# A change to a kernel

A Trainium2 kernel in Tile. Each change is traced through the code before it is run; then its result is given, and at the end why.

## The inputs

From the reference program:

~~~python
D_MODEL = 1024
BATCH = 1
SEQ = 512
DEPTH = 2
DEC_BATCH = 1
DEC_SEQ = 64
PAST_LEN = 512
CHUNK = 64
Q_BLOCK = 128
N_AB_LAYERS = (DEPTH + 1) // 2
N_SB_LAYERS = DEPTH // 2
N_SUB = 3
DN_HEADS = 8
DN_DK = 64
DN_DV = 64
DN_WIDTH = DN_HEADS * DN_DK
DN_CONV = 4
SC_WIDTH = D_MODEL // 2
SC_CONV = 3
AB_PROJ = 3 * DN_WIDTH + DN_HEADS * DN_DV + 2 * DN_HEADS + 3 * SC_WIDTH
AB_OUT = DN_HEADS * DN_DV + SC_WIDTH
SB_HEADS = 16
SB_DH = D_MODEL // SB_HEADS
SB_WIDTH = SB_HEADS * SB_DH
D_FF = 2816
NORM_EPS = 1e-6
kernel_name = 'hybrid_gdn_shortconv_stickbreak_stream_step'
~~~

The reference program's inputs, by name, type and shape:

~~~text
x_prompt: float32 [1, 512, 1024]
x_sample: float32 [1, 64, 1024]
c_prompt: float32 [1, 1024]
c_sample: float32 [1, 1024]
state_delta: float32 [1, 1, 8, 64, 64]
state_qkv_conv: float32 [1, 1, 3, 1536]
state_sconv: float32 [1, 1, 2, 512]
cache_k: float32 [1, 1, 16, 512, 64]
cache_v: float32 [1, 1, 16, 512, 64]
norm_g: float32 [2, 3, 1024]
ada_w: float32 [2, 1024, 9216]
ada_b: float32 [2, 9216]
ff_w_in: float32 [2, 2, 1024, 5632]
ff_w_out: float32 [2, 2, 2816, 1024]
ab_w_in: float32 [1, 1024, 3600]
ab_conv_qkv: float32 [1, 4, 1536]
dn_A_log: float32 [1, 8]
dn_dt_bias: float32 [1, 8]
dn_norm_g: float32 [1, 64]
sc_conv: float32 [1, 3, 512]
ab_w_out: float32 [1, 1024, 1024]
sb_w_qkv: float32 [1, 1024, 3072]
sb_w_out: float32 [1, 1024, 1024]
final_g: float32 [1024]
~~~

## The kernel

This version passes the check below. Parts that the changes do not touch are left out, as marked.

~~~python
from contextlib import ExitStack
import concourse.bass as bass
import concourse.tile as tile
from concourse import mybir
from concourse._compat import with_exitstack
import concourse._compat as _compat
def _warn_once_fixed(msg, *args, **kwargs):
    kwargs.pop("level", None)
    pass
_compat.warn_once_per_call_stack = _warn_once_fixed
_compat.log.warn_once_per_call_stack = _warn_once_fixed
try:
# ... lines 13 to 21 left out
OP = mybir.AluOpType
AX = mybir.AxisListType
P = 128
NT = 576
NPR = 512
HALF = ((0, 288), (288, 576))
GROUPS = (((0, 288, 0),), ((288, 512, 0), (512, 576, 1)))
D = 1024
# ... lines 30 to 47 stand in the diff
    for i in range(4):
        col[f"q{i}"] = i * P
        col[f"k{i}"] = 512 + i * P
        col[f"v{i}"] = 1024 + i * P
        col[f"z{i}"] = 1536 + i * P
        col[f"B{i}"] = 2064 + i * P
# ... lines 54 to 70 stand in the diff
        ("C1", "x1"), ("k3", "q3"), ("v3", "z3"), ("C2", "x2"), ("B1", "B2"), ("C3", "x3"), ("B3",)]
# ... lines 72 to 77 stand in the diff
        self.w, self.r, self.base, self.ring = {}, {}, {}, {}
    @staticmethod
    def region(ap):
        v = ap.ap
        if str(ap.space) == bass.MemoryType.DRAM:
            return 0, 1 << 40
        lo = ap.offset % v[0][0]
        return lo, lo + sum(abs(s) * (n - 1) for s, n in v[1:]) + 1
    @staticmethod
    def size(ap):
        n = 1
        for _, c in ap.ap[1:]:
# ... lines 90 to 94 left out
    def ready(self, *aps):
        return max(self._end(self.w, ap) for ap in aps)
    def alloc(self, key, bufs, name):
        ring = self.ring.setdefault(key, [])
        if len(ring) >= bufs:
            old = ring.pop(0)
            ends = [e for t in (self.w, self.r) for _, _, e in t.pop(old, ())]
            self.base[name] = max(ends, default=0.0)
        ring.append(name)
    def issue(self, eng, outs, ins, cost):
# ... lines 105 to 107 left out
        for ap in outs:
# ... lines 109 to 111 left out
        self.mark(outs, ins, end)
        return end
    def mark(self, outs, ins, end):
        for table, aps in ((self.w, outs), (self.r, ins)):
            for ap in aps:
# ... lines 117 to 119 left out
                rows.append((lo, hi, end))
class Eng:
    def __init__(self, model, name, eng):
        self.m, self.name, self.eng = model, name, eng
    def __getattr__(self, op):
        real = getattr(self.eng, op)
        def call(*args, **kw):
# ... lines 127 to 130 left out
            outs = [out] + ([kw["accum_out"]] if "accum_out" in kw else [])
# ... lines 132 to 136 left out
        ps = any(str(x.space) == bass.MemoryType.PSUM for x in ins + [out])
# ... lines 138 to 160 left out
class Ring:
    def __init__(self, model, pool, bufs=1):
        self.m, self.pool, self.bufs = model, pool, bufs
    def tile(self, shape, dt, name, bufs=None):
        kw = {"bufs": bufs} if bufs else {}
        t = self.pool.tile(shape, dt, name=name, **kw)
        self.m.alloc((id(self), name), bufs or self.bufs, t.tensor.name)
        return t
class Sched:
# ... lines 170 to 174 left out
    def clock(self):
        return self.m.t["PE"]
    def spawn(self, gen, at=0.0):
        t = [at, gen, False]
        self.tasks.append(t)
        return t
# ... lines 181 to 188 left out
    def tick(self):
        if self.running:
            return
        while True:
            due = [t for t in self.tasks if t[0] <= self.clock]
            if not due:
                return
            self._step(due[0])
    def finish(self, t):
        self.until(lambda: t[2])
    def until(self, done):
        while not done():
            u = min(self.tasks, key=lambda v: v[0])
            if u[0] > self.clock:
# ... lines 203 to 205 left out
def encoder_step(ctx: ExitStack, tc: tile.TileContext, a, o):
    nc = tc.nc
    M = Model()
    S = Sched(M)
    pairs = plan()
    grans, offs, off = [], {}, 0
    for i, pr in enumerate(pairs):
# ... lines 213 to 219 stand in the diff
    psum = Ring(M, ctx.enter_context(tc.tile_pool(name="psum", bufs=4, space=bass.MemoryType.PSUM)), 4)
    dram = Ring(M, ctx.enter_context(tc.tile_pool(name="dram", bufs=2, space=bass.MemoryType.DRAM)), 2)
    ctx.enter_context(tc.manual_schedule())
    V, A, G, T = (Eng(M, n, e) for n, e in (("DVE", nc.vector), ("ACT", nc.scalar), ("POOL", nc.gpsimd),
                                            ("PE", nc.tensor)))
    def dma(out, in_, eng="SP"):
        (nc.sync if eng == "SP" else nc.scalar).dma_start(out, in_)
        outs, ins = ([x] if hasattr(x.tensor, "bufs") else [] for x in (out, in_))
        ap = (outs or ins)[0]
        start = M.issue(eng, outs, ins, 60.0)
        M.t["DMA"] = max(M.t["DMA"], start + 1300.0) + 4.0 * ap.ap[0][1] * Model.size(ap) / 300.0
        M.mark(outs, ins, M.t["DMA"] + 700.0)
    NSM = a["small"].shape[1]
    x = base.tile([P, 8, NT], F32, name="x")
    small = base.tile([P, NSM], F32, name="small")
    cm = base.tile([P, 6, P], F32, name="cm")
    XH = base.tile([P, 8, NT], F32R, name="XH")
    XL = base.tile([P, 8, NT], F32R, name="XL")
    mod = base.tile([P, 2, 9, 8, 2], F32, name="mod")
    ones = base.tile([P, P], F32, name="ones")
    V.memset(ones, 1.0)
    dma(small, a["small"])
    ident, Ule, Lgt, Ulb, Lgb, vis = (cm[:, i, :] for i in range(6))
    sm = {}
    c0 = 0
    for n, sh in SMALL:
        k = 1
        for d in sh:
            k *= d
        v = small[:, c0:c0 + k]
        if len(sh) == 2:
            v = v.rearrange("p (a b) -> p a b", b=sh[1])
        if len(sh) == 3:
            v = v.rearrange("p (a b c) -> p a b c", b=sh[1], c=sh[2])
        sm[n] = v
        c0 += k
# ... lines 256 to 316 stand in the diff
        d = 3.17e-7
        for c1, c2 in ((0.703952253 * 2.38924456, -0.703952253), (1.5 * (1 + d), -0.5 * (1 + d))):
            V.tensor_mul(t, y, y)
# ... lines 320 to 326 stand in the diff
            A.activation(acc[half], x[:, 0, t0:t1], AF.Square)
            return
# ... lines 329 to 359 stand in the diff
        for c0, c1, g in GROUPS[half]:
            V.scalar_tensor_tensor(x[:, m, c0:c1], ps[:, c0 - t0:c1 - t0], mod[:, l, s * 3 + 2, m, g:g + 1],
                                   x[:, m, c0:c1], op0=OP.mult, op1=OP.add)
    aw = {}
    def ada_dma(pool, todo):
        if todo:
            l, n = todo.pop(0)
            aw[l, n] = pool.tile([P, D], F32, name="aw", bufs=3)
            dma(aw[l, n], a["ada"][l, n])
    def ada_tile(pool, cb, l, j, kt):
        w = aw.pop((l, j * 8 + kt))
        for g in range(2):
            jk = pool.tile([P, D], BF, name="jk")
            V.scalar_tensor_tensor(jk, w, 1.0, cb[:, g, :], op0=OP.mult, op1=OP.mult,
                                   accum_out=mod[:, l, j, kt, g:g + 1])
    def ada_end(l, j):
        m = mod[:, l, j]
        b = sm["ada_b"][:, l, j * 8:(j + 1) * 8].unsqueeze(2).to_broadcast([P, 8, 2])
        V.tensor_add(m, m, b)
        s, kind = divmod(j, 3)
        if kind == 1:
            gn = sm["norm_g"][:, l * 3 + s].unsqueeze(2).to_broadcast([P, 8, 2])
            V.scalar_tensor_tensor(m, m, 1.0, gn, op0=OP.add, op1=OP.mult)
        if kind == 2 and s != 1:
            V.tensor_scalar(m, m, 0.5, None, op0=OP.mult)
    hold = [False]
    def ada_task(pool, cb, todo, every):
        ahead = [(l, j * 8 + kt) for l, j in todo for kt in range(8)]
        ada_dma(pool, ahead)
        ada_dma(pool, ahead)
        yield S.clock + every
        for l, j in todo:
            for kt in range(8):
                while hold[0]:
                    yield S.clock + 1000.0
                ada_dma(pool, ahead)
                ada_tile(pool, cb, l, j, kt)
                yield max(S.clock + every, M.t["DVE"] - 1000.0)
            ada_end(l, j)
    def ada_cond(pool):
        cb = pool.tile([P, 2, D], F32, name="cb")
        dma(cb, bass.AP(tensor=a["c"].tensor, offset=a["c"].offset, ap=[[0, P], [D, 2], [1, D]]))
        A.activation(cb, cb, AF.Silu)
# ... lines 403 to 437 stand in the diff
                        A.activation(gate[half], ps, AF.Silu)
                    else:
                        h = pool.tile([P, 288], F32, name="hm", bufs=2)
# ... lines 441 to 456 stand in the diff
        sy = pool.tile([P, 8, NT], F32, name="sy")
        gh = pool.tile([P, 5, 8], F32R, name="gh")
        gl = pool.tile([P, 5, 8], F32R, name="gl")
        LgtR = pool.tile([P, P], F32R, name="LgtR")
        LgbR = pool.tile([P, P], F32R, name="LgbR")
        A.activation(LgtR, Lgt, AF.Copy)
        A.activation(LgbR, Lgb, AF.Copy)
# ... lines 464 to 470 left out
        def ab_task(ab):
            yield M.ready(ab[:64, 0:NT])
            pt = psum.tile([P, 5, 64], F32, name="a")
            for u in range(5):
                c = u * P
                if u < 4:
                    T.transpose(pt[:, u, :], ab[:64, c:c + P], ident[:64, :64])
                else:
                    for h in range(2):
                        T.matmul(pt[h * 64:h * 64 + 64, u, :], ab[:64, c:c + 64], ident[:64, :64], start=True, stop=True)
            tmp = t2k(P, 320).rearrange("p (i u h) -> p i u h", i=8, u=5)
            sa, beta, na, e, s1, p2, q, g = (tmp[:, i] for i in range(8))
            dtb = sm["dt_bias"][:, None, :].to_broadcast([P, 5, 8])
            V.tensor_add(sa, pt[:, :, 0:8], dtb)
            A.activation(beta, pt[:, :, 32:40], AF.Sigmoid)
            yield S.clock
# ... lines 487 to 489 left out
            A.activation(xa, sm["A_log"], AF.Exp)
            V.tensor_scalar(s1, e, 2.0, None, op0=OP.add)
# ... lines 492 to 495 left out
            for k in (13, 11, 9, 7, 5, 3):
                V.scalar_tensor_tensor(q, q, 1.0 / k, p2, op0=OP.add, op1=OP.mult)
            V.scalar_tensor_tensor(q, q, 1.0, s1, op0=OP.add, op1=OP.mult)
            V.tensor_scalar(sa, sa, 0.0, None, op0=OP.max)
            V.scalar_tensor_tensor(q, q, 2.0, sa, op0=OP.mult, op1=OP.add)
# ... lines 501 to 526 left out
                G.tensor_copy(raw[:, 515:518], sm["sconv_qkv"][:, i])
# ... lines 528 to 569 left out
        def gdn_pair(p, kq, vt):
# ... lines 571 to 615 left out
            c1, c3, c4, c5, c6, neg = (sc[:, i] for i in range(6))
# ... lines 617 to 630 left out
            for h in range(2):
                yield M.ready(DM[h])
                for n0 in (0, 2):
# ... lines 634 to 638 left out
                    for i in range(2):
                        n = n0 + i
                        ci = 2 * n + h
# ... lines 642 to 747 left out
        def gdn_chunks(p):
            ktok, stok, nv, sc, nat, DM, PS = ST[p]
            c1, c3, c4, c5, c6, neg = (sc[:, i] for i in range(6))
# ... lines 751 to 768 left out
            for n in range(4):
                xr = pool.tile([P, 2, 64], F32, name="xr")
                cs = slice(n * P, (n + 1) * P)
                if n:
                    pa = psum.tile([P, 2, 64], F32, name="a")
                    T.matmul(pa, kq[:, 0, cs], Sb, start=True, stop=True)
                    for h in range(2):
                        ci = 2 * n + h
# ... lines 777 to 780 left out
                    for h in range(2):
                        ci = 2 * n + h
# ... lines 783 to 791 left out
                for h in range(2):
                    ci = 2 * n + h
# ... lines 794 to 813 left out
                for h in range(2):
                    ci = 2 * n + h
# ... lines 816 to 847 left out
            V.scalar_tensor_tensor(sy[:, p, 0:NPR], pt.rearrange("p n t -> p (n t)"), sm["dn_g"], sy[:, p, 0:NPR],
                                   op0=OP.mult, op1=OP.mult)
# ... lines 850 to 853 left out
            V.scalar_tensor_tensor(sy[:, p, NPR:NT], pt, sm["dn_g"], sy[:, p, NPR:NT], op0=OP.mult, op1=OP.mult)
        zdone = set()
        raws, conv_in = {}, {}
        def evac_for(names):
            def evac(g, half, ps):
                nm = names[g]
                t0, t1 = HALF[half]
                c, i = nm[0], nm[1:]
                if nm == "ab":
                    if half == 0:
                        prev["ab"] = pool.tile([P, RAW], F32, name="raw", bufs=4)
# ... lines 865 to 869 left out
                if c in "kqv":
# ... lines 871 to 882 left out
                    if half == 1:
                        raw = raws.pop(nm)
                        out = {"k": lambda: KQ[i][:, 0], "q": lambda: KQ[i][:, 1], "v": lambda: VT[i]}[c]()
                        G.tensor_copy(cst[:, ti, 0], raw[:, 512:515])
                        G.tensor_copy(cst[:, ti, 1], raw[:, 579:582])
                        conv(raw, out, sm["w_qkv"][:, ti], 4, CV)
                        A.activation(out, out, AF.Silu)
                        if c == "v":
                            if i == 0:
                                S.finish(prev["abt"])
                            S.spawn(gdn_pair(i, KQ[i], VT[i]))
                            if i % 2:
                                S.spawn(solve(i // 2))
                elif c == "z":
                    A.activation(sy[:, i, t0:t1], ps, AF.Silu)
                    if half == 1:
                        zdone.add(i)
                elif c == "B":
                    if half == 0:
                        bt = pool.tile([P, RAW], F32, name="raw", bufs=4)[:, :NT]
                        conv_in["B", i] = bt
                    A.activation(conv_in["B", i][:, t0:t1], ps, AF.Copy)
                    if half == 1:
                        V.tensor_mul(sy[:, 4 + i], sy[:, 4 + i], conv_in["B", i])
                elif c == "C":
                    if half == 0:
                        conv_in["C"] = pool.tile([P, RAW], F32, name="raw", bufs=4)[:, :NT].rearrange("p (h t) -> p h t", h=2)
                    A.activation(conv_in["C"][:, half], ps, AF.Copy)
                elif c == "x":
                    if half == 0:
                        conv_in["x"] = pool.tile([P, RAW], F32, name="raw", bufs=4)
                        G.memset(conv_in["x"][:, 0:2], 0.0)
                        G.tensor_copy(conv_in["x"][:, 514:516], sm["sconv_sc"][:, i])
                        V.tensor_mul(conv_in["x"][:, 2:290], ps, conv_in["C"][:, 0])
                    else:
                        cx = conv_in["x"]
                        V.tensor_mul(cx[:, 290:514], ps[:, 0:224], conv_in["C"][:, 1, 0:224])
                        V.tensor_mul(cx[:, 516:580], ps[:, 224:288], conv_in["C"][:, 1, 224:288])
                        G.tensor_copy(sst[:, i, 0], cx[:, 512:514])
                        G.tensor_copy(sst[:, i, 1], cx[:, 578:580])
                        conv(cx, sy[:, 4 + i, 0:512], sm["w_sc"][:, i], 3, 512)
                        conv(cx[:, 514:580], sy[:, 4 + i, 512:576], sm["w_sc"][:, i], 3, 64)
# ... lines 925 to 931 stand in the diff
            else:
                dense(evac_for(names))
        S.until(lambda: len(gdn_tasks) > 2 and gdn_tasks[2][2])
        dma(x, xd)
        for i in range(4, 8):
# ... lines 937 to 944 stand in the diff
            V.tensor_sub(XL[:, i], sy[:, i], XH[:, i].bitcast(F32))
# ... lines 946 to 952 stand in the diff
        qbL = pool.tile([P, 9, P], F32R, name="qbL")
        inv = pool.tile([P, 64], F32, name="inv")
        zf = pool.tile([P, 64], F32, name="zf")
        V.memset(zf, 0.0)
        for qb in (qbH, qbL):
            for h in range(2):
                r, c = slice(h * 64, h * 64 + 64), slice(64 - h * 64, 128 - h * 64)
                V.tensor_copy(qb[r, :, c], zf[r, None, :].to_broadcast([64, 9, 64]))
        visb = vis[:, 0:64]
        V.tensor_scalar(inv, visb, -1.0, 1.0, op0=OP.mult, op1=OP.add)
# ... lines 963 to 965 left out
        def att_pair(p, qf, kf, vf):
            yield M.ready(qf, kf, vf)
            ck = pool.tile([P, NPR], F32, name="ck")
            dma(ck, a["ck"][p])
            vc = pool.tile([P, 4, P], F32, name="vc")
            dma(vc, a["cv"][p])
            dma(o["k"][p], kf)
            dma(o["v"][p], vf)
            kH = pool.tile([P, NT], F32R, name="kH")
            kL = pool.tile([P, NT], F32R, name="kL")
            cH = pool.tile([P, NPR], F32R, name="cH")
            cL = pool.tile([P, NPR], F32R, name="cL")
            A.activation(kH, kf, AF.Copy)
            V.tensor_sub(kL, kf, kH.bitcast(F32))
            for r in hs:
                dH = qbH[r, :, r]
                A.activation(dH, qf[r].rearrange("p (b t) -> p b t", t=64), AF.Copy)
                V.tensor_sub(qbL[r, :, r], qf[r].rearrange("p (b t) -> p b t", t=64), dH.bitcast(F32))
            vt = pool.tile([P, 5, P], F32, name="vtk")
            pt = psum.tile([P, 4, P], F32, name="a")
            for n in range(4):
                T.transpose(pt[:, n, :], vf[:, n * P:(n + 1) * P], ident)
            A.activation(vt[:, 0:4], pt, AF.Copy)
            pt = psum.tile([P, P], F32, name="a")
            T.transpose(pt[:64], vf[:, NPR:NT], ident)
            V.tensor_copy(vt[:64, 4], pt[:64])
            A.activation(cH, ck, AF.Copy)
            V.tensor_sub(cL, ck, cH.bitcast(F32))
            yield M.ready(cL)
            wts, sgs = {}, {}
            def scores(i):
                N = 64 * (i + 1) if i < 8 else NT
# ... lines 998 to 1016 left out
            def transp(i):
                sg = sgs.pop(i)
                N = 64 * (i + 1) if i < 8 else NT
                if i == 0:
                    wts[0] = pool.tile([P, 2, 2, 256], F32, name="wt0")
                if i == 4:
                    wts[1] = pool.tile([P, 4, 2, 256], F32, name="wt1")
                if i == 8:
                    wts[2] = pool.tile([P, 5, P], F32, name="wt2")
                nj = N // P
# ... lines 1027 to 1040 left out
                else:
                    w = wts[2]
                    A.activation(w[:, 0:4], pt, AF.Copy)
                    V.tensor_copy(w[:64, 4], pl[:64])
            def pv(gi):
                po = psum.tile([P, 256], F32, name="a")
                w = wts.pop(gi)
                if gi < 2:
                    nj = 2 * gi + 2
                    for j in range(nj):
                        q0 = 128 if j == nj - 1 else 0
                        for h, r in enumerate(hs):
                            T.matmul(po[r, q0:], vt[:, j, r], w[:, j, h, q0:], start=j == 0, stop=j == nj - 1)
                    A.activation(so[:, p, gi * 256:gi * 256 + 256], po, AF.Copy)
                else:
                    for j in range(5):
                        for h, r in enumerate(hs):
# ... lines 1058 to 1061 left out
                    A.activation(so[:, p, NPR:NT], po[:, 0:64], AF.Copy)
            scores(0)
            yield M.ready(sgs[0])
            for i in range(9):
                if i < 8:
                    scores(i + 1)
                    yield M.ready(sgs[i])
                transp(i)
                if i in (3, 7, 8):
                    yield M.ready(wts[{3: 0, 7: 1, 8: 2}[i]])
                    pv({3: 0, 7: 1, 8: 2}[i])
                else:
                    yield S.clock + 300.0
        def evac_for(names):
            def evac(g, half, ps):
                nm = names[g]
                t0, t1 = HALF[half]
                c, i = nm[0], int(nm[1:])
                if half == 0:
                    qkv[nm] = pool.tile([P, NT], F32, name=c + "f", bufs=2)
                A.activation(qkv[nm][:, t0:t1], ps, AF.Copy)
                if c == "v" and half == 1:
                    if i:
                        S.finish(att_tasks[i - 1])
                    att_tasks.append(S.spawn(att_pair(i, qkv.pop(f"q{i}"), qkv.pop(f"k{i}"), qkv.pop(f"v{i}"))))
# ... lines 1087 to 1093 stand in the diff
        for gi, ks in enumerate(SBO):
            for i in ks:
                S.finish(att_tasks[i])
# ... lines 1097 to 1141 stand in the diff
        mp = Ring(M, mp)
        task = mixer0(mp, task, npool)
    with tc.tile_pool(name="ada", bufs=1) as ap, tc.tile_pool(name="ffn", bufs=1) as fp:
        ap, fp = Ring(M, ap), Ring(M, fp)
        cb = ada_cond(ap)
        at = S.spawn(ada_task(ap, cb, [(1, j) for j in range(9)], 8500.0))
        task = ffn(0, 2, fp, task, modulated(npool, 1, 0))
        task = ffn(1, 0, fp, task, modulated(npool, 1, 1))
        assert at[2]
    with tc.tile_pool(name="m1", bufs=1) as mp:
        mp = Ring(M, mp)
        task = mixer1(mp, task, npool)
    with tc.tile_pool(name="ffn", bufs=1) as fp:
        fp = Ring(M, fp)
        task = ffn(1, 2, fp, task, final)
# ... lines 1157 to 1163 stand in the diff
    from concourse import mybir as _mybir
    from concourse.bass_utils import run_bass_kernel_spmd as _run
    a = {k: _np.asarray(v) for k, v in inputs.items()}
    f32 = _np.float32
    cols = lambda v: v.reshape(-1, P).T
    src = {}
    for f in range(4):
        src["in", f] = a["ff_w_in"][f // 2, f % 2]
        src["out", f] = a["ff_w_out"][f // 2, f % 2]
    src["ab", 0] = a["ab_w_in"][0]
    src["abo", 0] = a["ab_w_out"][0]
    src["sb", 0] = a["sb_w_qkv"][0]
    src["sbo", 0] = a["sb_w_out"][0]
    wab = _np.zeros((D, P), f32)
    wab[:, 0:8] = a["ab_w_in"][0][:, 2048:2056]
# ... lines 1179 to 1188 stand in the diff
    ada = a["ada_w"].transpose(0, 2, 1).reshape(2, 72, P, D)
    bc = lambda v: _np.tile(v.reshape(1, -1), (P, 1))
    parts = {
        "ada_b": a["ada_b"].reshape(2 * 72, P).T,
        "norm_g": cols(a["norm_g"]),
        "final_g": cols(a["final_g"]),
        "w_qkv": a["ab_conv_qkv"][0].T.reshape(12, P, 4).transpose(1, 0, 2).reshape(P, -1),
        "w_sc": a["sc_conv"][0].T.reshape(4, P, 3).transpose(1, 0, 2).reshape(P, -1),
        "dn_g": _np.concatenate([a["dn_norm_g"][0], a["dn_norm_g"][0]]).reshape(P, 1),
# ... lines 1198 to 1203 stand in the diff
    i = _np.arange(P)
    r, c = i[:, None], i[None, :]
    same = (r // 64) == (c // 64)
    cm = _np.stack([r == c, r <= c, r > c, (r <= c) & same, (r > c) & same,
                    (c < r % 64) & (c < 64)], axis=1).astype(f32)
    ck = a["cache_k"][0, 0].transpose(0, 2, 1).reshape(8, P, 512)
    cv = a["cache_v"][0, 0].reshape(8, 2, 4, P, 64).transpose(0, 3, 2, 1, 4).reshape(8, P, 4, P)
# ... lines 1211 to 1216 stand in the diff
    outs = {"y": (P, 8, NT), "delta": (P, 2, 4, 64), "qkvconv": (P, 12, 2, 3), "sconv": (P, 4, 2, 2),
            "k": (8, P, NT), "v": (8, P, NT)}
    nc = _bacc.Bacc("TRN2", target_bir_lowering=False, num_devices=1)
    ia = {k: nc.dram_tensor(f"in_{k}", v.shape, _mybir.dt.from_np(v.dtype), kind="ExternalInput").ap()
          for k, v in arrays.items()}
    oa = {k: nc.dram_tensor(f"out_{k}", s, _mybir.dt.float32, kind="ExternalOutput").ap() for k, s in outs.items()}
    with tile.TileContext(nc) as tc:
        encoder_step(tc, ia, oa)
    res = _run(nc, [{f"in_{k}": v for k, v in arrays.items()}], core_ids=[0])
    got = {k: _np.asarray(res.results[0][f"out_{k}"]) for k in outs}
    y = got["y"].transpose(2, 1, 0).reshape(NT, D)
    delta = got["delta"].transpose(1, 2, 0, 3).reshape(2, 8, 64, 64)
    qc = got["qkvconv"].transpose(2, 3, 1, 0).reshape(2, 3, 1536)
    sc = got["sconv"].transpose(2, 3, 1, 0).reshape(2, 2, 512)
    kk = got["k"].reshape(16, 64, NT).transpose(0, 2, 1)
    vv = got["v"].reshape(16, 64, NT).transpose(0, 2, 1)
    t = _np.ascontiguousarray
# ... lines 1234 to 1238 left out
~~~

## The check

Each version is built for the chip and then run in the instruction-level simulator with its race detector on. The run must end, and the outputs must be finite and agree with the reference within bounds. A version can fail by a data race, a semaphore race, a deadlock, NaN or inf, wrong values, a read of memory that it has not written, or a refusal by the build. The simulator fills memory that was never written with NaN and refuses most reads of bytes that still belong to an earlier tile. Tile gives a tile its slot at its first write; tiles of one tag take their slots in the order in which the code first writes them, while other ready work may be reordered; a deadlock over slots is found when the kernel is built.

## Change 1, to the kernel above

~~~diff
--- before.py
+++ after.py
@@ -30,18 +30,22 @@
 FF = 2816
 CHUNKS = ((0, 8), (8, 8), (16, 6))
 EPS = 1e-6
+LOV = (2, 5)
 RAW = 582
 CV = 579
 SOFF = 515
 def plan():
     out = []
+    def two(tiles):
+        n = max(1, len(tiles) // 2)
+        out.append([tiles[:n], tiles[n:]] if len(tiles) > 1 else [tiles])
     def ffn(f):
         for j0, nj in CHUNKS:
             for j in range(j0, j0 + nj):
-                out.append([("in", f, tuple(range(8)), j * P), ("in", f, tuple(range(8)), FF + j * P)])
+                two([("in", f, tuple(range(8)), j * P), ("in", f, tuple(range(8)), FF + j * P)])
             ks = tuple(range(j0, j0 + nj))
-            for m in range(0, 8, 2):
-                out.append([("out", f, ks, m * P), ("out", f, ks, (m + 1) * P)])
+            for ms in outs(nj):
+                two([("out", f, ks, m * P) for m in ms])
     k8 = tuple(range(8))
     ffn(0)
     col = {"ab": "ab"}
@@ -54,17 +58,17 @@
         col[f"C{i}"] = 2576 + i * P
         col[f"x{i}"] = 3088 + i * P
     for pr in MIX0:
-        out.append([("ab", 0, k8, col[n]) for n in pr])
-    for ks in ((4, 5, 6, 7), (0, 1, 2, 3)):
-        for m in range(0, 8, 2):
-            out.append([("abo", 0, ks, m * P), ("abo", 0, ks, (m + 1) * P)])
+        two([("ab", 0, k8, col[n]) for n in pr])
+    for ks in ABO:
+        for ms in outs(len(ks)):
+            two([("abo", 0, ks, m * P) for m in ms])
     ffn(1)
     ffn(2)
     for pr in MIX1:
-        out.append([("sb", 0, k8, {"q": 0, "k": 1024, "v": 2048}[n[0]] + int(n[1:]) * P) for n in pr])
+        two([("sb", 0, k8, {"q": 0, "k": 1024, "v": 2048}[n[0]] + int(n[1:]) * P) for n in pr])
     for ks in SBO:
-        for m in range(0, 8, 2):
-            out.append([("sbo", 0, ks, m * P), ("sbo", 0, ks, (m + 1) * P)])
+        for ms in outs(len(ks)):
+            two([("sbo", 0, ks, m * P) for m in ms])
     ffn(3)
     return out
 MIX0 = [("ab", "k0"), ("q0", "v0"), ("k1", "q1"), ("v1", "z0"), ("C0", "x0"), ("k2", "q2"), ("v2", "z1"), ("B0", "z2"),
@@ -72,6 +76,12 @@
 _m1 = [f"{c}{i}" for i in range(8) for c in "qkv"]
 MIX1 = [(_m1[i], _m1[i + 1]) for i in range(0, 24, 2)]
 SBO = ((0, 1, 2, 3, 4, 5), (6, 7))
+ABO = ((4, 5, 6, 7), (0, 1, 2, 3))
+def blocks(gr):
+    return sum(len(t[2]) for t in gr)
+def outs(nk):
+    n = 2 if nk > 4 else (4 if nk > 2 else 8)
+    return [tuple(range(m, m + n)) for m in range(0, 8, n)]
 class Model:
     def __init__(self):
         self.t = {"PE": 0.0, "DVE": 0.0, "ACT": 0.0, "POOL": 0.0, "SP": 0.0, "DMA": 0.0}
@@ -213,7 +223,7 @@
         for g, gr in enumerate(pr):
             grans.append((i, g))
             offs[i, g] = off
-            off += P * len(gr[2]) * P
+            off += P * blocks(gr) * P
     base = Ring(M, ctx.enter_context(tc.tile_pool(name="base", bufs=1)), 1)
     wst = Ring(M, ctx.enter_context(tc.tile_pool(name="wst", bufs=3)), 3)
     wsp = Ring(M, ctx.enter_context(tc.tile_pool(name="wsp", bufs=2)), 2)
@@ -256,61 +266,99 @@
     st, wt = {}, {}
     nxt = [0]
     share = [False]
+    paused = [False]
     def w_dma():
         if nxt[0] < len(grans):
             i, g = grans[nxt[0]]
             nxt[0] += 1
-            n = len(pairs[i][g][2]) * P
+            n = blocks(pairs[i][g]) * P
             t = wst.tile([P, 1024], F32, name="stage")
             st[i, g] = t
             dma(t[:, :n], bass.AP(tensor=a["w"].tensor, offset=a["w"].offset + offs[i, g],
                                                 ap=[[n, P], [1, n]]))
-    def w_prep(i, g):
+    def w_prep(i, g, E=None):
         if i >= len(pairs) or g >= len(pairs[i]):
             return
         if g == 0:
             wt[i] = (wsp.tile([P, 2048], F32R, name="wh"), wsp.tile([P, 2048], F32R, name="wl"))
         h, l = wt[i]
         s = st.pop((i, g))
-        b = 0 if g == 0 else len(pairs[i][0][2]) * P
-        n = len(pairs[i][g][2]) * P
+        b = 0 if g == 0 else blocks(pairs[i][0]) * P
+        n = blocks(pairs[i][g]) * P
         A.activation(h[:, b:b + n], s[:, :n], AF.Copy)
-        E = G if share[0] and M.t["POOL"] + 1.1 * n < M.t["DVE"] else V
+        E = E or G if E or share[0] and M.t["POOL"] + 1.1 * n < M.t["DVE"] else V
         E.tensor_sub(l[:, b:b + n], s[:, :n], h[:, b:b + n].bitcast(F32))
-        w_dma()
+        if not paused[0]:
+            w_dma()
     pos = [0]
-    def dense(evac, ks=None, inter=False, before=None, mid=None):
-        i = pos[0]
-        pos[0] += 1
-        gr = pairs[i]
-        wh, wl = wt.pop(i)
+    def dense(evacs, ks=None, inter=False, mid=None):
+        evacs = evacs if isinstance(evacs, (list, tuple)) else [evacs]
+        i0, n = pos[0], len(evacs)
+        pos[0] += n
+        wts = [None] * n
         for half, (t0, t1) in enumerate(HALF):
-            if half == 0 and before:
-                before()
             if half == 1 and mid:
                 mid()
-            w_prep(i + 1, half)
-            ps = [psum.tile([P, 288], F32, name="d") for _ in gr]
-            nk = [len(g[2]) for g in gr]
-            def mm(g, k):
-                c = (nk[0] * g + k) * P
-                kt = (ks or gr[g][2])[k]
-                f, l = k == 0, k == nk[g] - 1
-                T.matmul(ps[g], wh[:, c:c + P], XH[:, kt, t0:t1] if ks is None else SRC[0][:, kt, t0:t1], start=f, stop=False)
-                T.matmul(ps[g], wh[:, c:c + P], XL[:, kt, t0:t1] if ks is None else SRC[1][:, kt, t0:t1], start=False, stop=False)
-                T.matmul(ps[g], wl[:, c:c + P], XH[:, kt, t0:t1] if ks is None else SRC[0][:, kt, t0:t1], start=False, stop=l)
-                S.tick()
-            if inter and half == 0 and len(gr) == 2:
-                for k in range(nk[0]):
+            for q in range(n):
+                i = i0 + q
+                tiles = [t for gr in pairs[i] for t in gr]
+                if half == 0:
+                    wts[q] = wt.pop(i)
+                wh, wl = wts[q]
+                if n == 1:
+                    w_prep(i + 1, half)
+                elif half == q:
+                    w_prep(i + 1, 0)
+                    w_prep(i + 1, 1)
+                nk = len(tiles[0][2])
+                ps = {}
+                def mm(g, k):
+                    c = (nk * g + k) * P
+                    kt = (ks or tiles[g][2])[k]
+                    f, l = k == 0, k == nk - 1
+                    H, L = (XH, XL) if ks is None else SRC
+                    if f:
+                        ps[g] = psum.tile([P, 288], F32, name="d")
+                    T.matmul(ps[g], wh[:, c:c + P], H[:, kt, t0:t1], start=f, stop=False)
+                    T.matmul(ps[g], wh[:, c:c + P], L[:, kt, t0:t1], start=False, stop=False)
+                    T.matmul(ps[g], wl[:, c:c + P], H[:, kt, t0:t1], start=False, stop=l)
+                    S.tick()
+                if inter and q == 0 and len(tiles) == 2:
+                    for k in range(nk):
+                        for g in range(2):
+                            mm(g, k)
                     for g in range(2):
-                        mm(g, k)
+                        evacs[q](g, half, ps[g])
+                else:
+                    for g in range(len(tiles)):
+                        for k in range(nk):
+                            mm(g, k)
+                        evacs[q](g, half, ps[g])
+    def dense_first(evacs, feed):
+        pos[0] = 2
+        ps = {}
+        def mm(q, kt):
+            wh, wl = wt[q]
+            for half, (t0, t1) in enumerate(HALF):
                 for g in range(2):
-                    evac(g, half, ps[g])
-            else:
-                for g in range(len(gr)):
-                    for k in range(nk[g]):
-                        mm(g, k)
-                    evac(g, half, ps[g])
+                    c = (8 * g + kt) * P
+                    if kt == 0:
+                        ps[q, g, half] = psum.tile([P, 288], F32, name="da"[q])
+                    T.matmul(ps[q, g, half], wh[:, c:c + P], XH[:, kt, t0:t1], start=kt == 0, stop=False)
+                    T.matmul(ps[q, g, half], wh[:, c:c + P], XL[:, kt, t0:t1], start=False, stop=False)
+                    T.matmul(ps[q, g, half], wl[:, c:c + P], XH[:, kt, t0:t1], start=False, stop=kt == 7)
+        for kt in range(8):
+            feed(kt)
+            for q in range(2):
+                mm(q, kt)
+                if kt == 7:
+                    wt.pop(q)
+                    if q == 0:
+                        w_prep(2, 0)
+                        w_prep(2, 1)
+                    for half in range(2):
+                        for g in range(2):
+                            evacs[q](g, half, ps[q, g, half])
     SRC = [None, None]
     def rsqrt(v, y, t):
         V.tensor_scalar(y.bitcast(I32), v.bitcast(I32), -0.5, float(0x5F1FFFF9), op0=OP.mult, op1=OP.add)
@@ -320,7 +368,7 @@
             V.scalar_tensor_tensor(t, t, c2, v, op0=OP.mult, op1=OP.mult)
             V.scalar_tensor_tensor(y, t, c1, y, op0=OP.add, op1=OP.mult)
     acc = {}
-    def stats(pool, m, half):
+    def stats(pool, m, half, E=G):
         t0, t1 = HALF[half]
         if m == 0:
             acc[half] = pool.tile([P, 288], F32, name=f"acc{half}")
@@ -329,31 +377,41 @@
         q = pool.tile([P, 288], F32, name="sq", bufs=2)
         A.activation(q, x[:, m, t0:t1], AF.Square)
         if m < 7:
-            G.tensor_add(acc[half], acc[half], q)
+            E.tensor_add(acc[half], acc[half], q)
         else:
             acc["last", half] = q
-    def norm(pool, half, out):
+    def norm_r(pool, half):
         ps = psum.tile([P, 288], F32, name="a")
         T.matmul(ps, ones, acc[half], start=True, stop=False)
         T.matmul(ps, ones, acc["last", half], start=False, stop=True)
-        v = pool.tile([P, 288], F32, name="hf", bufs=2)
+        v = pool.tile([P, 288], F32, name="hf", bufs=3)
         V.tensor_scalar(v, ps, 1.0 / D, EPS, op0=OP.mult, op1=OP.add)
         r = pool.tile([P, 288], F32, name="nr", bufs=2)
-        t = pool.tile([P, 288], F32, name="hu", bufs=2)
+        t = pool.tile([P, 288], F32, name="hu")
         rsqrt(v, r, t)
+        return r
+    def norm(pool, half, out):
+        r = norm_r(pool, half)
+        yield M.ready(r) - 1500.0
         for kt in range(8):
             out(kt, half, r)
-    def modulated(pool, l, s):
+            yield S.clock + 800.0
+    def modulated(pool, l, s, first=False):
         def out(kt, half, r):
             t0 = HALF[half][0]
-            hf = pool.tile([P, 288], F32, name="hf", bufs=2)
-            u = pool.tile([P, 288], F32, name="hu", bufs=2)
-            G.tensor_mul(u, x[:, kt, t0:t0 + 288], r)
+            u = pool.tile([P, 288], F32, name="hf", bufs=3)
             for c0, c1, g in GROUPS[half]:
-                V.tensor_scalar(hf[:, c0 - t0:c1 - t0], u[:, c0 - t0:c1 - t0], mod[:, l, s * 3 + 1, kt, g:g + 1],
-                                mod[:, l, s * 3, kt, g:g + 1], op0=OP.mult, op1=OP.add)
-            A.activation(XH[:, kt, t0:t0 + 288], hf, AF.Copy)
-            V.tensor_sub(XL[:, kt, t0:t0 + 288], hf, XH[:, kt, t0:t0 + 288].bitcast(F32))
+                V.scalar_tensor_tensor(u[:, c0 - t0:c1 - t0], x[:, kt, c0:c1], mod[:, l, s * 3 + 1, kt, g:g + 1],
+                                       r[:, c0 - t0:c1 - t0], op0=OP.mult, op1=OP.mult)
+            for c0, c1, g in GROUPS[half]:
+                v, sh = u[:, c0 - t0:c1 - t0], mod[:, l, s * 3, kt, g:g + 1]
+                if half and not first:
+                    V.tensor_scalar(v, v, sh, None, op0=OP.add)
+                else:
+                    A.activation(v, v, AF.Identity, bias=sh)
+            A.activation(XH[:, kt, t0:t0 + 288], u, AF.Copy)
+            E = V if kt in LOV and not first else G
+            E.tensor_sub(XL[:, kt, t0:t0 + 288], u, XH[:, kt, t0:t0 + 288].bitcast(F32))
         return out
     def residual(l, s, m, half, ps):
         t0 = HALF[half][0]
@@ -403,35 +461,35 @@
         return cb
     def last_pairs(pool, l, s, ks, out):
         task = {}
-        def mk(m0):
+        def mk(ms):
             def evac(g, half, ps):
-                residual(l, s, m0 + g, half, ps)
-                stats(pool, m0 + g, half)
-                if m0 == 6 and g == 1:
+                residual(l, s, ms[g], half, ps)
+                stats(pool, ms[g], half)
+                if ms[g] == 7:
                     task[half] = S.spawn(norm_task(half))
             return evac
         def norm_task(half):
             yield M.ready(acc[half], acc["last", half])
-            norm(pool, half, out)
-        for m0 in (0, 2, 4, 6):
-            if m0 == 6:
-                hold[0] = True
-            dense(mk(m0), ks=ks)
+            yield from norm(pool, half, out)
+        mss = outs(len(ks))
+        for ms in mss[:-2]:
+            dense(mk(ms), ks=ks)
+        hold[0] = True
+        dense([mk(ms) for ms in mss[-2:]], ks=ks)
         return task
-    def start_sub(task, evac, **kw):
+    def start_sub(task, evacs):
         def mid():
             S.finish(task[1])
             hold[0] = False
         S.finish(task[0])
-        dense(evac, inter=True, mid=mid, **kw)
+        dense(evacs, inter=True, mid=mid)
     def ffn(l, s, pool, task, out):
-        first = True
         for ci, (j0, nj) in enumerate(CHUNKS):
             HH = pool.tile([P, 8, NT], F32R, name="HH")
             HL = pool.tile([P, 8, NT], F32R, name="HL")
             for jj in range(nj):
                 gate = {}
-                def evac(g, half, ps, jj=jj):
+                def evac(g, half, ps, jj=jj, gate=gate):
                     t0, t1 = HALF[half]
                     if g == 0:
                         gate[half] = pool.tile([P, 288], F32, name="sg", bufs=2)
@@ -441,16 +499,20 @@
                         V.tensor_mul(h, gate[half], ps)
                         A.activation(HH[:, jj, t0:t1], h, AF.Copy)
                         V.tensor_sub(HL[:, jj, t0:t1], h, HH[:, jj, t0:t1].bitcast(F32))
-                if first:
-                    first = False
-                    start_sub(task, evac)
+                if ci == 0 and jj == 0:
+                    ev0 = evac
+                elif ci == 0 and jj == 1:
+                    if callable(task):
+                        dense_first([ev0, evac], task)
+                    else:
+                        start_sub(task, [ev0, evac])
                 else:
                     dense(evac)
             SRC[0], SRC[1] = HH, HL
             ks = tuple(range(nj))
             if ci < 2:
-                for m0 in (0, 2, 4, 6):
-                    dense(lambda g, half, ps: residual(l, s, m0 + g, half, ps), ks=ks)
+                for ms in outs(nj):
+                    dense(lambda g, half, ps: residual(l, s, ms[g], half, ps), ks=ks)
             else:
                 return last_pairs(npool, l, s, ks, out)
     def mixer0(pool, task, npool):
@@ -925,7 +987,9 @@
             return evac
         for n, names in enumerate(MIX0):
             if n == 0:
-                start_sub(task, evac_for(names))
+                continue
+            if n == 1:
+                start_sub(task, [evac_for(MIX0[0]), evac_for(names)])
                 share[0] = True
                 xd = dram.tile([P, 8, NT], F32, name="xd")
                 dma(xd, x)
@@ -937,8 +1001,8 @@
             A.activation(XH[:, i], sy[:, i], AF.Copy)
             V.tensor_sub(XL[:, i], sy[:, i], XH[:, i].bitcast(F32))
         SRC[0], SRC[1] = XH, XL
-        for m0 in (0, 2, 4, 6):
-            dense(lambda g, half, ps: residual(0, 1, m0 + g, half, ps), ks=(4, 5, 6, 7))
+        for ms in outs(4):
+            dense(lambda g, half, ps: residual(0, 1, ms[g], half, ps), ks=ABO[0])
         for i in range(4):
             S.until(lambda: len(gdn_tasks) > i and gdn_tasks[i][2])
             A.activation(XH[:, i], sy[:, i], AF.Copy)
@@ -946,7 +1010,7 @@
         dma(o["qkvconv"], cst)
         dma(o["sconv"], sst)
         share[0] = False
-        return last_pairs(npool, 0, 1, (0, 1, 2, 3), modulated(npool, 0, 2))
+        return last_pairs(npool, 0, 1, ABO[1], modulated(npool, 0, 2))
     def mixer1(pool, task, npool):
         so = pool.tile([P, 8, NT], F32, name="so")
         qbH = pool.tile([P, 9, P], F32R, name="qbH")
@@ -1087,7 +1151,9 @@
             return evac
         for n, names in enumerate(MIX1):
             if n == 0:
-                start_sub(task, evac_for(names))
+                continue
+            if n == 1:
+                start_sub(task, [evac_for(MIX1[0]), evac_for(names)])
             else:
                 dense(evac_for(names))
         SRC[0], SRC[1] = XH, XL
@@ -1097,45 +1163,98 @@
                 A.activation(XH[:, i], so[:, i], AF.Copy)
                 V.tensor_sub(XL[:, i], so[:, i], XH[:, i].bitcast(F32))
             if gi < len(SBO) - 1:
-                for m0 in (0, 2, 4, 6):
-                    dense(lambda g, half, ps: residual(1, 1, m0 + g, half, ps), ks=ks)
+                for ms in outs(len(ks)):
+                    dense(lambda g, half, ps: residual(1, 1, ms[g], half, ps), ks=ks)
             else:
                 return last_pairs(npool, 1, 1, ks, modulated(npool, 1, 2))
     npool = Ring(M, ctx.enter_context(tc.tile_pool(name="npool", bufs=1)), 1)
     yo = {}
     def final(kt, half, r):
         t0, t1 = HALF[half]
-        y = npool.tile([P, 288], F32, name="hf", bufs=2)
+        y = npool.tile([P, 288], F32, name="hf", bufs=3)
         V.scalar_tensor_tensor(y, x[:, kt, t0:t1], sm["final_g"][:, kt:kt + 1], r, op0=OP.mult, op1=OP.mult)
         dma(o["y"][:, kt, t0:t1], y)
     task = {}
-    def begin(half):
-        yield 0.0
-        norm(npool, half, modulated(npool, 0, 0))
     with tc.tile_pool(name="ada", bufs=1) as ap, tc.tile_pool(name="ffn", bufs=1) as fp:
         ap, fp = Ring(M, ap), Ring(M, fp)
-        cb = ada_cond(ap)
-        dma(x, a["x"])
-        for _ in range(3):
-            w_dma()
-        dma(cm, a["cm"])
+        crow = [ap.tile([P, D], F32, name="awp", bufs=3)[0:1] for _ in range(2)]
+        for g in range(2):
+            dma(crow[g], a["c"][g:g + 1, :])
+        for m in range(0, 8, 2):
+            dma(x[:, m:m + 2], a["x"][:, m:m + 2])
+        paused[0] = True
+        aws = {}
+        def ada0_dma(k):
+            if k < 8:
+                aws[k] = ap.tile([P, D], F32, name="awp", bufs=3)
+                dma(aws[k], a["ada0"][k])
+        def ada_load(kt):
+            if kt < 8:
+                aw[0, kt] = ap.tile([P, D], F32, name="aw", bufs=3)
+                dma(aw[0, kt], a["ada"][0, kt])
+        for k in range(3):
+            ada0_dma(k)
+        cT = ap.tile([P, 8, 2], F32, name="cT")
+        A.activation(cT, sm["cT"], AF.Silu)
+        cb = ap.tile([P, 2, D], F32, name="cb")
+        pbs = {}
+        for g in range(2):
+            for h in range(2):
+                pbs[g, h] = psum.tile([P, 512], F32, name="a")
+                T.matmul(pbs[g, h], ones[0:1], crow[g][:, h * 512:h * 512 + 512], start=True, stop=True)
         for m in range(8):
             for half in range(2):
-                stats(npool, m, half)
-        ahead = [(0, j * 8 + kt) for kt in range(8) for j in (1, 0)]
-        for _ in range(3):
-            ada_dma(ap, ahead)
+                stats(npool, m, half, V)
+            if m % 2 and m < 8:
+                g, h = m // 4, m // 2 % 2
+                A.activation(cb[:, g, h * 512:h * 512 + 512], pbs[g, h], AF.Silu)
+        v = ap.tile([P, NT], F32, name="n0v")
+        r = ap.tile([P, NT], F32, name="n0r")
+        t = ap.tile([P, NT], F32, name="n0t")
+        for half, (t0, t1) in enumerate(HALF):
+            ps = psum.tile([P, 288], F32, name="a")
+            T.matmul(ps, ones, acc[half], start=True, stop=False)
+            T.matmul(ps, ones, acc["last", half], start=False, stop=True)
+            V.tensor_scalar(v[:, t0:t1], ps, 1.0 / D, EPS, op0=OP.mult, op1=OP.add)
+        rsqrt(v, r, t)
+        pr = [psum.tile([2, 512], F32, name="d") for _ in range(2)]
+        for k in range(8):
+            for h in range(2):
+                T.matmul(pr[h], cT[:, k], aws[k][:, h * 512:h * 512 + 512], start=k == 0, stop=k == 7)
+            ada0_dma(k + 3)
+            if k in (5, 6, 7):
+                w_dma()
+        for kt in range(3):
+            ada_load(kt)
+        row = ap.tile([P, D], F32, name="awp", bufs=3)[0:2]
+        for h in range(2):
+            A.activation(row[:, h * 512:h * 512 + 512], pr[h], AF.Copy)
+        pc = psum.tile([P, 8, 2], F32, name="d")
         for kt in range(8):
-            for j in (1, 0):
-                ada_tile(ap, cb, 0, j, kt)
-                ada_dma(ap, ahead)
+            T.matmul(pc[:, kt], row[:, kt * P:(kt + 1) * P], sm["e2"][0:2], start=True, stop=True)
+        V.tensor_copy(mod[:, 0, 1], pc)
         ada_end(0, 1)
-        ada_end(0, 0)
         w_prep(0, 0)
         w_prep(0, 1)
-        for half in range(2):
-            task[half] = S.spawn(begin(half))
-        at = S.spawn(ada_task(ap, cb, [(0, j) for j in range(2, 9)], 6000.0))
+        w_dma()
+        w_prep(1, 0, G)
+        w_dma()
+        w_prep(1, 1, G)
+        out0 = modulated(npool, 0, 0, first=True)
+        def feed(kt):
+            ada_tile(ap, cb, 0, 0, kt)
+            m = mod[:, 0, 0, kt]
+            V.tensor_scalar(m, m, sm["ada_b"][:, 0, kt:kt + 1], None, op0=OP.add)
+            ada_load(kt + 3)
+            if kt == 4:
+                paused[0] = False
+                for _ in range(3):
+                    w_dma()
+                dma(cm, a["cm"])
+            for half, (t0, t1) in enumerate(HALF):
+                out0(kt, half, r[:, t0:t1])
+        task = feed
+        at = S.spawn(ada_task(ap, cb, [(0, j) for j in range(2, 9)], 5600.0))
         task = ffn(0, 0, fp, task, modulated(npool, 0, 1))
         assert at[2]
     with tc.tile_pool(name="m0", bufs=1) as mp:
@@ -1157,7 +1276,7 @@
         S.finish(task[0])
         S.finish(task[1])
 SMALL = [("ada_b", (2, 72)), ("norm_g", (6, 8)), ("final_g", (8,)), ("w_qkv", (12, 4)), ("w_sc", (4, 3)),
-         ("dn_g", (1,)), ("dt_bias", (8,)), ("A_log", (8,)), ("sconv_qkv", (12, 3)), ("sconv_sc", (4, 2))]
+         ("dn_g", (1,)), ("dt_bias", (8,)), ("A_log", (8,)), ("sconv_qkv", (12, 3)), ("sconv_sc", (4, 2)), ("cT", (8, 2)), ("e2", (2,))]
 def kernel(**inputs):
     import numpy as _np
     import concourse.bacc as _bacc
@@ -1179,10 +1298,13 @@
     wab[:, 32:40] = a["ab_w_in"][0][:, 2056:2064]
     flat = []
     for pr in plan():
-        for s, f, ks, c in pr:
-            w = wab if c == "ab" else src[s, f][:, c:c + P]
-            w = w[ks[0] * P:(ks[-1] + 1) * P]
-            flat.append(w.reshape(len(ks), P, P).transpose(1, 0, 2).ravel())
+        for gr in pr:
+            tiles = []
+            for s, f, ks, c in gr:
+                w = wab if c == "ab" else src[s, f][:, c:c + P]
+                w = w[ks[0] * P:(ks[-1] + 1) * P]
+                tiles.append(w.reshape(len(ks), P, P).transpose(1, 0, 2))
+            flat.append(_np.concatenate(tiles, axis=1).ravel())
     w = _np.concatenate(flat)
     xall = _np.concatenate([a["x_prompt"][0], a["x_sample"][0]], axis=0)
     xT = xall.T.reshape(8, P, NT).transpose(1, 0, 2)
@@ -1198,6 +1320,8 @@
         "dt_bias": bc(a["dn_dt_bias"][0]),
         "A_log": bc(a["dn_A_log"][0]),
         "sconv_qkv": a["state_qkv_conv"][0, 0].T.reshape(12, P, 3).transpose(1, 0, 2).reshape(P, -1),
+        "cT": _np.stack([a["c_prompt"][0], a["c_sample"][0]], axis=1).reshape(8, P, 2).transpose(1, 0, 2).reshape(P, 16),
+        "e2": _np.eye(P, 2, dtype=f32),
         "sconv_sc": a["state_sconv"][0, 0].T.reshape(4, P, 2).transpose(1, 0, 2).reshape(P, -1),
     }
     small = _np.concatenate([parts[n] for n, _ in SMALL], axis=1)
@@ -1211,6 +1335,7 @@
     arrays = {
         "w": w, "x": xT, "ada": ada, "small": small, "cm": cm, "ck": ck, "cv": cv,
         "c": _np.concatenate([a["c_prompt"], a["c_sample"]], axis=0),
+        "ada0": a["ada_w"][0, :, D:2 * D].reshape(8, P, D),
         "sdelta": a["state_delta"][0, 0].reshape(4, P, 64).transpose(1, 0, 2),
     }
     arrays = {k: _np.ascontiguousarray(v) for k, v in arrays.items()}
~~~

### Trace

1. Hunks in order.
- `plan`/`outs`/`blocks`: a granule becomes a list of tiles, and output pairs hold 2, 4 or 8 tiles (tags `stage`, `wh`, `wl`).
- `w_dma`/`w_prep`: adds `paused` and an engine override.
- `dense`: can run two pairs interleaved. PSUM tag `d` is taken at `k == 0`. `dense_first` is new (tags `d`, `a`).
- `stats`/`norm_r`/`norm`/`modulated`: `hf` goes to 3 bufs, `hu` to 1, `norm` becomes a generator, and an ACT Identity with bias is added.
- `last_pairs`/`start_sub`/`ffn`/mixers: call sites.
- Prologue: adds `crow`, `aws`, `row` (tag `awp`, 3 bufs), `cT`, `cb`, `pbs`, `n0v/n0r/n0t`, `pr`, `pc`, `feed`. `dma(cm, ...)` moves.
- Host: `cT`, `e2`, `ada0`, and granule packing.

2. Do the granules fit `stage` [P,1024] and `wh` [P,2048]? nk=8 gives 2 tiles, one per granule, 1024 columns. nk=6 gives 768. nk=4 gives 4 tiles, 2 per granule, 8 blocks, 1024. nk=2 gives 8 tiles, 4 per granule, 1024. All fit. `c = (nk * g + k) * P` over the flattened tiles matches `b = blocks(pairs[i][0]) * P` and the host concatenation on axis 1.

3. For SBO[1], `outs(2)` has one entry. `mss[:-2]` is empty and `mss[-2:]` has length 1, so n=1 and the plan holds one pair. For ABO[1], `outs(4)` has two entries, n=2. Counts of `pos` agree with `plan`.

4. Slots of `wh`/`wl` (bufs 2) in `dense` with n=2. Half 0, q 0 preps pair i0+1 into the slot of pair i0-1, whose matmuls are all issued. Half 0 q 1 and half 1 q 0 prep nothing. Half 1, q 1 preps pair i0+2 into pair i0's slot, after pair i0's half-1 matmuls were issued. `wt.pop(i0+1)` at half 0 finds the entry just made. No cycle forms.

5. Staging in the prologue. `w_dma` at k=5,6,7 loads (0,0),(0,1),(1,0), 3 of 3 slots. `w_prep(0,0)` and `w_prep(0,1)` free two without refilling, since `paused`. Then `w_dma` loads (1,1), `w_prep(1,0,G)` runs, `w_dma` loads (2,0), and `w_prep(1,1,G)` runs. `E or G if E or share...` parses as `(E or G) if (...) else V`, which yields G. At `feed(4)`, three `w_dma` follow: (2,1), (3,0), (3,1). Tile (2,0) is still unread, so four tiles are wanted in 3 slots. The DMA of (3,1) waits for the release of (2,0), read by `w_prep(2, 0)` in `dense_first` at kt 7, q 0.

6. Does anything `w_prep(2, 0)` needs sit behind that DMA? The kernel runs under `tc.manual_schedule()`, and `dma` defaults to `nc.sync`. `ada_load(kt + 3)` stands before the `w_dma` calls, so at kt=4 `aw[0,7]` is already issued. `ada_load(8..10)` do nothing. After (3,1), SP holds `dma(cm, ...)`. `cm` feeds `ident` and the masks, which no printed prologue line reads (`pc` uses `sm["e2"]`). `ada_task` DMAs need `S.tick`, which `dense_first` never calls. So `feed(5..7)` and the kt 7 matmuls need no further SP work. `w_prep(2,0)` writes `wh` in pair 0's slot after `mm(0,7)`, frees (2,0), and issues (4,0). SP then unblocks. (4,0) waits on (2,1), read by the next call `w_prep(2,1)`. The stall resolves.

7. Tag `awp`, 3 slots. Written in order: crow0, crow1, aws0, aws1, aws2, and so on. aws1 needs crow0's slot and aws2 needs crow1's. Those are read by the `pbs` matmuls, traced later but dependent only on `ones`, `crow` and four `a` slots. Their DMAs are ahead on SP, so no cycle arises. aws[k+3] reuses aws[k]'s slot, and `ada0_dma(k + 3)` follows the matmuls reading aws[k]. Ring order: crow0 s0, crow1 s1, aws0 s2, aws1 s0, aws2 s1, aws3 s2, which is aws0's. `row` follows aws7 and takes aws5's slot, already read.

8. PSUM tag `a`, 4 slots. The four `pbs` fill it, each [P,512] fp32, one bank. They are read by Silu at m=1,3,5,7 as (0,0),(0,1),(1,0),(1,1), which covers all of `cb`. The two norm `ps` tiles come after those reads. In `dense_first`, q=1 holds four `a` tiles, and `feed` allocates no PSUM. Tag `d` holds pr0, pr1, pc, all read before q=0's four tiles need them. Each group has its own tile and `start=kt == 0`, as the Trainium skill, page "PSUM — Partial Sum Buffer", requires of a first matmul.

9. The `pc[:, kt]` matmuls each use `start=True` in one bank, on disjoint columns, with nothing accumulating. The bits clear but the data stays. Only partitions 0:2 of `row` and `e2` are read, and both are written. `pr[h]` is [2,512] = silu(c)ᵀ·`ada_w[0][:, D:2D]`, which is j=1, the same columns `a["ada"][0, 8+kt]` held. `mod[:,0,1]` is filled before `ada_end(0,1)`.

10. j=0: `feed` pops `aw[0, kt]`, loaded three ahead in 3 bufs, then adds `ada_b[:,0,kt]`. `ada_end(0,0)` did only the add (kind 0). `out0` then computes x·scale·r plus shift, which equals the old (x·r)·scale+shift. The shift is written before its read in the same `feed`.

11. `ada_task` timing. It is spawned at 0 and first steps in the `dense` of jj=2, after all `aw[0,0..7]` are consumed. `mod[:,0,2]` is needed at the first `residual`, after 6 pairs. Each pair is 96 matmuls. Nine steps at 5600 make about 50 µs of model clock. The cost model lines are left out, so neither this margin nor `assert at[2]` can be computed. The task has 57 steps, about 320 µs. Its last `ada_tile` must come before `hold[0] = True`, now one pair earlier. About 30 pairs run in that span, which needs about 10.7 µs each. The printed lines do not settle this.

12. `hf` with the generator `norm`: each `u` is written and read inside one `out` call, and `v` inside `norm_r`. `nr` has 2 bufs for two halves, and `hu` is used within `rsqrt` only. In `last_pairs`, the half-0 task writes `XH` half-0 columns. In the mixers, SRC is `XH`, but the remaining matmuls read half-1 columns. With n=2, `ms[g] == 7` at half 0 falls in q=1, after all half-0 matmuls. `start_sub` finishes task[0] first and task[1] at `mid`. `gate=gate` binds a dict per evac, and `sg` 2 bufs alternate write then read.

13. Space. The prologue adds `awp` 12 KiB, `n0*` 6.75 KiB and `cT`. In npool, `hf` +1 and `hu` −1 cancel. Known sum in KiB: base about 61, wst 12, wsp 32, npool about 11, ada (awp 12, aw 12, cb 8, jk 2, n0 7) 41, ffn about 40.5. The total is about 198 against roughly 208 usable, with room left. `G.tensor_sub` writes F32R from SBUF operands only, a form `w_prep` already allowed on G.

14. Weighing. No certain fault was found. The riskiest new access is the fourth `stage` DMA at `feed(4)`, closed by `ada_load(kt + 3)` standing before it and by `w_prep(2, 0)` needing no later SP work. The next risk is the schedule-dependent `assert at[2]` and the `mod[:,0,2]` timing, which rest on omitted cost lines. The forecast is a pass.

Verdict before the run: it passes the check (chance of passing: 66 in 100).

### Result

The version deadlocked.

~~~text
DeadlockException: Deadlock detected!
Tile stage_6620 (needed by I-6621, InstDMACopy from kernel.py::236) is waiting for a slot of tag 'stage' (without tag= or offset=, a tile's tag is its name) of pool 'wst' (bufs=3); all of that tag's slots are held by stage_6291, stage_6445, stage_6560.
If the tiles on a line above must be live at the same time, raise bufs= for their tag or give some of them another tag.
  line 1348, in kernel: with tile.TileContext(nc) as tc:
~~~

## Trying a fix

The message says that I-6621, a DMA, needs stage_6620 while stage_6291, stage_6445 and stage_6560 hold all three `stage` slots. Steps 5 and 6 count four unread tiles at `feed(4)` but treat only the first stall. (2,0) is unread there, and three `w_dma()` calls add (2,1), (3,0) and (3,1). Afterwards each `w_prep` pops one tile and requests one, so four stay unread: every weight DMA waits for a `w_prep` traced later, blocking SP meanwhile. Any SP transfer queued behind it and needed before that `w_prep` closes a cycle. Judged by the numbering, that is likely in `mixer0`, on a state load or the `xd` traffic; the exact transfer rests on left-out lines. The `range(3)` at `kt == 4` set this off. One repair is to bring the lookahead back to three, and the surplus call is its source.

~~~diff
--- before.py
+++ after.py
@@ -1249,5 +1249,5 @@
             if kt == 4:
                 paused[0] = False
-                for _ in range(3):
+                for _ in range(2):
                     w_dma()
                 dma(cm, a["cm"])
~~~

At `feed(4)` the unread tiles become (2,0), (2,1) and (3,0), exactly three. `w_prep(2, 0)` then requests (3,1) after the reads that free its slot, and every later request follows the same pattern, so no weight DMA waits for a later-traced reader. Granule order and space stay the same. The remaining risk is a fault hidden behind the deadlock: four live `raw` tiles in the first mixer pairs, or the model-clock `assert at[2]`. A pass is more likely than not. Chance of passing: 83 in 100.

The patched version passed the check.

The run confirms that one `w_dma()` fewer at `feed(4)` clears the deadlock. It does not show which SP load closed the cycle: the try's placing in `mixer0` was a guess at left-out lines. The patch cures the fault for the check, though the patched version was not run on a chip. It gives up no early loading: the fourth tile had to wait for the read of (2,0) in either version. Dropping the `w_dma()` between `w_prep(1, 0, G)` and `w_prep(1, 1, G)` would bring the count to three as well. Both risks in the forecast stayed within the check.

## Why change 1 failed

A prefetch DMA cannot cause this deadlock when the last reader of the slot it waits for is already traced ahead of it. Under `tc.manual_schedule()`, when that reader is traced later, the DMA blocks SP until then, and the program deadlocks if a load behind it feeds work that must come before that reader. The kernel runs under `tc.manual_schedule()`, so each engine issues its instructions in the order written, and such work also holds back a reader that stands behind it on the same engine.

Before the change, three priming loads filled three slots, and `w_prep` called `w_dma()` after the copy and the subtraction that free the oldest one.

On a chip. The build stops while the instructions are being ordered, so no program exists and nothing reaches a chip.

The trace in hindsight. Step 5 counted correctly: "four tiles are wanted in 3 slots". Step 6 went wrong by closing with "The stall resolves". It followed the ring to (4,0) and stopped, taking the excess for a single event in the prologue. One call further, `w_prep(2,1)` issues (4,1), which waits on (3,0), read only in the next `dense`.

No step then visited the later SP loads that share the queue with a blocked stage DMA. Two of the printed ones are `dma(cb, ...)` before the Silu in `ada_cond`, and `dma(ck, a["ck"][p])` before `A.activation(cH, ck, AF.Copy)` in `att_pair`. Each consumer can stand on ACT ahead of the `w_prep` that would free the slot. Step 14 repeated the error by treating `feed(4)` as the only exposed place.

To carry over. When a change moves the priming loads of a prefetch ring that refills once per read, count loads minus reads where the steady state begins. If that exceeds `bufs`, follow it through the whole kernel and test every other DMA on the same queue whose consumer stands before the next ring reader.
